# A change to a kernel

A Trainium2 kernel in raw Bass. Each change is traced through the code before it is run; then its result is given, and at the end why.

## The inputs

From the reference program:

~~~python
D_MODEL = 1024
BATCH = 1
SEQ = 256
DEPTH = 2
HEAD_DIM = 64
A_HEADS = D_MODEL // (4 * HEAD_DIM)
B_HEADS = D_MODEL // (2 * HEAD_DIM)
C_HEADS = D_MODEL // HEAD_DIM
A_QK = A_HEADS * 2 * HEAD_DIM
A_VW = A_HEADS * 2 * HEAD_DIM
B_W = B_HEADS * HEAD_DIM
C_W = C_HEADS * HEAD_DIM
EVEN_SPLITS = (A_QK, 2 * A_QK, 2 * A_QK + A_VW, 2 * A_QK + A_VW + B_W,
               2 * A_QK + A_VW + 2 * B_W, 2 * A_QK + A_VW + 3 * B_W)
EVEN_IN = 2 * A_QK + A_VW + 3 * B_W + B_HEADS
EVEN_OUT = A_VW + B_W
N_GROUPS = 4
N_EXPERTS = 8
TOP_K = 2
D_EXPERT = D_MODEL // 2
ROPE_THETA = 10000.0
Q_BLOCK = 128
RMS_EPS = 1e-6
FORGET_BIAS = 3.0
MAX_POS_OFFSET = 1024
kernel_name = 'hybrid_diff_fox_stickbreak_hmoe'
_drawn_inputs = setup_inputs
def setup_inputs(seed: int = 0) -> dict:
    key = jax.random.key(seed)
    ks = jax.random.split(key, 32)
    f32 = jnp.float32
    def nrm(k, shape, s):
        return jax.random.normal(k, shape, f32) * s
    n_even = (DEPTH + 1) // 2
    n_odd = DEPTH // 2
    D = D_MODEL
    positions = (jnp.arange(SEQ, dtype=jnp.int32)[None, :]
                 + jax.random.randint(ks[2], (BATCH, 1), 0, MAX_POS_OFFSET, dtype=jnp.int32))
    return {
        'x': nrm(ks[0], (BATCH, SEQ, D), 1.0),
        'c': nrm(ks[1], (BATCH, D), 1.0),
        'positions': positions,
        'mod_w': nrm(ks[3], (DEPTH, D, 6 * D), 0.5 * D ** -0.5),
        'mod_b': nrm(ks[4], (DEPTH, 6 * D), 0.02),
        'norm1_g': 1.0 + nrm(ks[5], (DEPTH, D), 0.02),
        'norm2_g': 1.0 + nrm(ks[6], (DEPTH, D), 0.02),
        'ev_w_in': nrm(ks[7], (n_even, D, EVEN_IN), D ** -0.5),
        'ev_b_f': FORGET_BIAS + nrm(ks[8], (n_even, B_HEADS), 0.5),
        'ev_qn_a': 1.0 + nrm(ks[9], (n_even, HEAD_DIM), 0.02),
        'ev_kn_a': 1.0 + nrm(ks[10], (n_even, HEAD_DIM), 0.02),
        'ev_lam': nrm(ks[11], (n_even, 4, HEAD_DIM), 0.1),
        'ev_subln_g': 1.0 + nrm(ks[12], (n_even, 2 * HEAD_DIM), 0.02),
        'ev_qn_b': 1.0 + nrm(ks[13], (n_even, HEAD_DIM), 0.02),
        'ev_kn_b': 1.0 + nrm(ks[14], (n_even, HEAD_DIM), 0.02),
        'ev_w_out': nrm(ks[15], (n_even, EVEN_OUT, D), EVEN_OUT ** -0.5),
        'od_w_in': nrm(ks[16], (n_odd, D, 3 * C_W), D ** -0.5),
        'od_w_out': nrm(ks[17], (n_odd, C_W, D), C_W ** -0.5),
        'moe_w_gr': nrm(ks[18], (DEPTH, D, N_GROUPS), D ** -0.5),
        'moe_b_gr': nrm(ks[19], (DEPTH, N_GROUPS), 0.01),
        'moe_w_er': nrm(ks[20], (DEPTH, N_GROUPS, D, N_EXPERTS), D ** -0.5),
        'moe_b_er': nrm(ks[21], (DEPTH, N_GROUPS, N_EXPERTS), 0.01),
        'moe_w1': nrm(ks[22], (DEPTH, N_GROUPS, N_EXPERTS, D, D_EXPERT), D ** -0.5),
        'moe_w3': nrm(ks[23], (DEPTH, N_GROUPS, N_EXPERTS, D, D_EXPERT), D ** -0.5),
        'moe_w2': nrm(ks[24], (DEPTH, N_GROUPS, N_EXPERTS, D_EXPERT, D), D_EXPERT ** -0.5),
    }
def setup_inputs(seed=0):
    import zlib
    import numpy as np
    out = dict(_drawn_inputs(seed))
    spreads = {}
    factors = {'norm1_g': 6.726,
     'norm2_g': 3.399,
     'ev_qn_a': 8.0,
     'ev_kn_a': 8.0,
     'ev_lam': 2.701,
     'ev_subln_g': 8.0,
     'ev_qn_b': 8.0,
     'ev_kn_b': 8.0,
     'moe_b_gr': 8.0,
     'moe_b_er': 6.251}
    for name, (base, spread) in spreads.items():
        noise = np.random.default_rng([zlib.crc32(name.encode()), seed]).standard_normal(out[name].shape)
        drawn = base * np.exp(spread * noise) if base else spread * noise
        out[name] = __import__('jax').numpy.asarray(drawn.astype(out[name].dtype))
    for name, factor in factors.items():
        out[name] = (out[name] * factor).astype(out[name].dtype)
    return out
~~~

## The kernel

This version passes the check below. Parts that the changes do not touch are left out, as marked.

~~~python
import math
from contextlib import ExitStack
import numpy as np
import concourse.bass as bass
from concourse import mybir
ALU = mybir.AluOpType
ACT = mybir.ActivationFunctionType
F32 = mybir.dt.float32
I32 = mybir.dt.int32
AX_X = mybir.AxisListType.X
P = 128
D = 1024
T = 256
TT = T // P
KC = D // P
DEPTH = 2
HD = 64
NHH = 16
GROUPS = 4
EXPERTS = 8
NE = GROUPS * EXPERTS
# ... lines 22 to 24 left out
SEATS = 32
ROUNDS = T // SEATS
QUADS = NE // 4
COL = 512
RING = 6
IN_UNITS = 6
OUT_UNITS = D // COL
FIRST, GATE1, SECOND, GATE2, NEXT, HIGH = range(6)
MOD_ROWS = ((0, 1), (2,), (3, 4), (5,), (0, 1), (0, 1))
# ... lines 34 to 52 left out
    return [i for i, part in LATE_PARTS[l].get(step, []) if part == 1]
EXPERT_SLOTS = RING + 2
LATE_SUMS_BANK = 5
# ... lines 56 to 62 stand in the diff
LAST_UNITS = list(range(12)) + [u for u in range(12) if u not in ALONE]
LAG = (2, 3)
SECOND_AT = 8
# ... lines 66 to 90 left out
FAR = -1e30
# ... lines 92 to 142 left out
        self.eng, self.sem, self.n, self.more = eng, sem, 0, 0
    def link(self, ins):
        self.n += 1
        ins.then_inc(self.sem, 1)
        self.eng.wait_ge(self.sem, self.n + self.more)
class Machine:
    pass
def allocate(nc, ctx):
    m = Machine()
    def sb(name, shape, dt=F32):
        return ctx.enter_context(nc.sbuf_tensor(name, shape, dt))
    def sem(name):
        return ctx.enter_context(nc.semaphore(name))
    m.bank = [ctx.enter_context(nc.psum_tensor(f"bank{i}", [P, COL], F32)) for i in range(8)]
# ... lines 157 to 165 left out
    m.hT = m.tokens[:, TT * D:TT * D + KC * T].rearrange("p (k t) -> p k t", k=KC)
    m.h = sb("h", [P, TT, D])
    m.gate1 = m.work[:, 4 * COL:6 * COL]
# ... lines 169 to 172 left out
    m.shift = sb("shift", [P, KC])
    m.next_scale = sb("next_scale", [P, KC])
    m.next_shift = sb("next_shift", [P, KC])
    m.region = sb("region", [P, 7 * D + SPARE])
# ... lines 177 to 183 left out
    m.sel = m.region[:, D + FE:D + FE + TT * P].rearrange("p (t s) -> p t s", t=TT)
# ... lines 185 to 197 left out
    m.tmp = m.work[:, 6 * COL:7 * COL]
# ... lines 199 to 211 left out
    m.upper = sb("upper", [P, P])
    m.above = sb("above", [P, P])
    m.ones = sb("ones", [P, T])
    m.pick = sb("pick", [P, 2, P])
    m.hot = sb("hot", [P, 4])
# ... lines 217 to 220 left out
    m.iota = sb("iota", [P, T])
# ... lines 222 to 235 left out
    m.cum_k = m.h[:, 1, 0:T]
    m.log_f2 = m.h[:, 1, T:2 * T].rearrange("p (t h) -> p t h", t=TT)
    m.f_part = m.h[:, 1, 2 * T:3 * T]
    m.sq_sum = sb("sq_sum", [P, 8])
    m.rstd = sb("rstd", [P, 8])
    m.low = sb("low", [P, NHH, TT])
    m.row_sum = sb("row_sum", [P, NHH, TT])
    m.row_inv = sb("row_inv", [P, NHH, TT])
# ... lines 244 to 250 stand in the diff
    m.sent = sb("sent", [P, TT, NE])
    m.weight = sb("weight", [P, NE])
    m.rank = sb("rank", [P, TT, NE + 4])
    m.most = sb("most", [P, 1])
    m.rounds_f = sb("rounds_f", [P, ROUNDS])
    m.over = sb("over", [P, ROUNDS])
    m.over_i = sb("over_i", [P, ROUNDS], I32)
    m.ring_full = [sem(f"ring_full{i}") for i in range(EXPERT_SLOTS)]
    m.alone_full = sem("alone_full")
    m.low_full = [sem(f"low_full{i}") for i in range(2)]
    m.last_full = sem("last_full")
    m.apart_full = sem("apart_full")
    m.lead_full = sem("lead_full")
    m.ring_used = sem("ring_used")
    m.mod_used = sem("mod_used")
    m.got = {n: sem(f"got_{n}") for n in ("x", "c", "small", "mod_cols", "late_cols", "gate_b", "router")}
    m.stored = sem("stored")
# ... lines 268 to 281 stand in the diff
        for path in ("first", "more"):
            if l and path == "first":
# ... lines 284 to 295 stand in the diff
    if path == "first":
        eng.wait_ge(m.ring_used, l * (LAYER_UNITS - EXPERT_UNITS) + PE_UNITS[l] + units + QUAD_UNITS * n)
    else:
        eng.wait_ge(m.moe[l, path]["used"], units + QUAD_UNITS * n)
def expert_unit(m, a, l, quad, u, halves=False):
    which, rest = divmod(u, 4)
    w = a[("moe_w1", "moe_w3", "moe_w2")[which]][l]
# ... lines 303 to 318 left out
def program_sync(sp, m, a, out):
# ... lines 320 to 357 left out
    for l in range(DEPTH):
        g0 = l * LAYER_UNITS + PE_UNITS[l]
        for u in range(0 if l else RING, DENSE_UNITS[l]):
            if l and u <= RING:
                i = EXPERT_UNITS - len(ALONE) - EXPERT_SLOTS + (u + 1 if u else 0)
                sp.wait_ge(m.ring_used, released(l - 1, i))
# ... lines 364 to 367 left out
            if l == 0 and u == GATE_LOADS_AT:
                sp.wait_ge(m.s["gate_b_clear"], 1)
                load_gate_b(sp, m, a, 0)
            if l == 0 and u == COL_LOADS_AT:
                for layer, group in LATE_COLS:
                    load_mod_cols(sp, m, a, layer, group, m.got["late_cols"])
# ... lines 374 to 380 stand in the diff
        def expert_load(i, quad, u, halves=False, lo=0):
            slot = expert_slot(l, i)
            tile, source = unit_tile(m.slots[slot], u, halves), expert_unit(m, a, l, quad, u, halves)
# ... lines 384 to 391 left out
        def apart_loads():
            sp.dma_start(m.apart.unsqueeze(1), expert_unit(m, a, l, QUADS - 1, ALONE[1])).then_inc(m.apart_full, 16)
            sp.dma_start(m.shared.unsqueeze(1), expert_unit(m, a, l, QUADS - 1, SHARED)[:, :, 0:2 * D]).then_inc(
                m.apart_full, 16)
        for i in range(PAIR_UNITS):
# ... lines 397 to 408 left out
            if i == ALONE_AT[l]:
                sp.wait_ge(m.s["sums_added"], l + 1)
                sp.wait_ge(m.s["row_made"], 4 * l + 2)
# ... lines 412 to 415 left out
        with sp.Fori(1, LAST_PAIR) as d:
            for i in range(PAIR_UNITS):
                sp.wait_ge(m.ring_used, g0 + i - EXPERT_SLOTS + 1 + PAIR_UNITS * d)
                expert_load(i, 2 * d + i // QUAD_UNITS, i % QUAD_UNITS)
        s = m.moe[l, "more"]
        sp.wait_ge(m.s["over_ready"], l + 1)
        with sp.If(sp.value_load(m.over_i[0:1, 1:2]) > 0):
            sp.wait_ge(m.ring_used, g0 + PAIR_UNITS * LAST_PAIR)
            with sp.Fori(1, ROUNDS) as r:
                with sp.Fori(0, QUADS) as quad:
                    n = (r - 1) * QUADS + quad
                    for u in range(QUAD_UNITS):
                        if u >= RING:
                            sp.wait_ge(s["used"], QUAD_UNITS * n + u - RING + 1)
# ... lines 430 to 436 stand in the diff
    rows = out.rearrange("b (t p) d -> p (b t) d", p=P)
    for i in range(OUT_UNITS * TT):
        half, t = divmod(i, TT)
        cols = slice(half * COL, (half + 1) * COL)
        sp.wait_ge(m.s["y1_ready" if t else "y_ready"], half + 1)
        sp.dma_start(rows[:, t, cols], m.x[:, t, cols]).then_inc(m.stored, 16)
    sp.wait_ge(m.stored, 16 * OUT_UNITS * TT)
IN_ORDER = [[0, 1, 2, 3, 4, 5], [0, 2, 4, 1, 3, 5]]
def program_pool(pool, m):
    done, step = m.s["consts"], m.pool_step
    def mask(tile, pattern, mult, op, fill, base=0):
        return pool.affine_select(out=tile, in_=tile, compare_op=op, fill=fill, base=base,
                                  pattern=pattern, channel_multiplier=mult)
    pool.memset(m.eps[:, :], EPS).then_inc(m.s["eps_ready"], 1)
    pool.memset(m.ident[:, :], 0.0).then_inc(step, 1)
    for i in range(2):
        pool.memset(m.first_b[i][:, :], 0.0).then_inc(m.s["first_b_clear"], 1)
    pool.memset(m.ones[:, :], 1.0).then_inc(done, 1)
# ... lines 455 to 469 left out
    for lo in (0, 2 * P):
# ... lines 471 to 476 left out
    for b in range(4):
        ins = mask(m.pick[:, b % 2, :], [[0, P]], 1, ALU.not_equal, 1.0, base=-32 * b)
# ... lines 479 to 496 left out
    for lo, base in ((0, -1), (P, P - 1), (2 * P, -1)):
# ... lines 498 to 507 left out
    for half in range(2):
# ... lines 509 to 542 left out
    lo, second = MOD_ROWS[group][0], int(group == SECOND)
# ... lines 544 to 552 left out
def program_tensor(pe, m):
    s, bank = m.s, m.bank
# ... lines 555 to 558 left out
    def mod_products(l, group, e):
# ... lines 560 to 568 left out
        for k in range(rows * e, rows * e + rows):
            for i in range(8 // rows):
                j, first, end = (i, k == 0, k == KC - 1) if rows == 2 else (2 * (k % 2) + i, k < 2, k >= KC - 2)
# ... lines 572 to 607 left out
    def mod_row(l, group, half):
# ... lines 609 to 613 left out
        if group == GATE1 and half == 1:
            pe.wait_ge(s["row_ready"], 4 * l + 1)
        picked, rows = (m.ones[:, 0:P], m.gate_sum[:, half * COL:(half + 1) * COL]) if by_dve else (m.pick[:, half, :], m.part[:, :])
        pe.matmul(bank[row_bank(group, half)][:, :], picked, rows, start=True, stop=True).then_inc(s["row_made"], 1)
# ... lines 618 to 624 left out
    def products(b, t, w, ks, cols=COL):
        for k in ks:
            last = pe.matmul(bank[b][:, 0:cols], m.hT[:, k, t * P:(t + 1) * P], w[:, k, :],
                             start=(k == 0), stop=(k == KC - 1))
        return last
    def forget_gates():
        pe.wait_ge(m.got["small"], 16 * SMALL_LOADS)
        for k in range(KC):
# ... lines 633 to 645 stand in the diff
        pe.matmul(bank[7][:, 16:24], m.upper[:, :], f0, start=True, stop=True)
        pe.matmul(bank[7][:, 24:32], m.ones[:, 0:P], f0, start=True, stop=False)
        pe.matmul(bank[7][:, 24:32], m.upper[:, :], f1, start=False, stop=True)
# ... lines 649 to 655 stand in the diff
        done = TT * IN_UNITS * l
        if l == 0 and i < LOW_ITEMS and 0 in parts:
            pe.wait_ge(m.low_full[u], 16)
        if parts[-1 if l == 0 and i < LOW_ITEMS else 0] == (l == 0 and i < LOW_ITEMS):
            full(l, IN_AT[l][u])
        if 0 in parts:
            if i >= EARLY_ITEMS + 2:
                pe.wait_ge(s["proj_copied"], done + i - 1)
            elif i >= 4:
                pe.wait_ge(s["proj_copied"], done + i - 3)
# ... lines 666 to 725 left out
        last = {}
        for t, lo, n in ((0, 0, P), (1, P, T)):
# ... lines 728 to 735 left out
        for half in range(2):
# ... lines 737 to 745 left out
    def mix_values(w, n):
        pe.wait_ge(s["pT_copied"], n + 1)
        out, wide = (w * 2 * HD, 2 * HD) if w < 4 else ((w - 4) * HD + COL, HD)
        half, lo = divmod(out, COL)
# ... lines 750 to 760 left out
    def mix_pair(j):
# ... lines 762 to 765 left out
        for t, lo, n in ((0, 0, T), (1, P, P)):
            for i in range(2):
                w = 2 * j + i
                ins = pe.matmul(out[64 * i:64 * i + 64, lo:lo + n], m.v[:, t, w * HD:(w + 1) * HD],
                                m.pT4[w % 4][:, t * T:t * T + n], start=(t == 0), stop=(t == 1),
                                skip_group_check=True, tile_position=(0, 64 * i))
                if t == 1:
                    ins.then_inc(s["pv_done"], 1)
# ... lines 774 to 781 left out
    def project_out(l, half, i):
# ... lines 783 to 787 left out
            pe.wait_ge(s["oT_copied"], 2 * TT + TT)
        if half == 0 and i >= 2:
            pe.wait_ge(s["out_moved"], 8 * l + i - 1)
# ... lines 791 to 796 stand in the diff
            chunk = m.mixed[:, k, :] if l == 1 and half == 0 else m.hT[:, 4 * half + k, :]
            last = pe.matmul(bank[out_bank(half, i)][:, :], chunk[:, t * P:(t + 1) * P],
                             w[:, k, u * COL:(u + 1) * COL], start=(k == 0), stop=(k == 3))
        last.then_inc(s["out_done"] if i < 3 else m.ring_used, 1)
# ... lines 801 to 854 left out
    def turn_rows(l):
        pe.wait_ge(s["bias_ready"], l + 1)
        pe.wait_ge(s["part_ready"], PARTS[l][GATE2])
        for t in range(TT):
            pe.wait_ge(s["x_added"], TT * 2 * l + t + 1)
# ... lines 860 to 862 left out
    def route(l):
        for t in range(TT):
# ... lines 865 to 867 left out
            for k in range(KC):
                last = pe.matmul(b, m.hT[:, k, t * P:(t + 1) * P], m.r_w[:, l, k, :], start=(k == 0), stop=(k == KC - 1),
                                 skip_group_check=True)
        last.then_inc(s["routed"], 1)
        mod_row(l, GATE2, 0)
        for b in range(4, 8):
            half, t = divmod(b - 4, 2)
            last = pe.matmul(bank[b][:, :], m.ident[:, :], m.x[:, t, half * COL:(half + 1) * COL],
                             start=True, stop=False, skip_group_check=True)
# ... lines 877 to 905 stand in the diff
                                     start=(k == 0), stop=(k == KC - 1),
                                     skip_group_check=True, tile_position=(0, 32 * j))
# ... lines 908 to 914 stand in the diff
        pe.wait_ge(e["hid_ready"], n + 1)
        for c in range(FC):
            last = pe.transpose(bank[2][:, c * P:(c + 1) * P], m.hid[:, c:FE:FC], m.ident[:, :])
        last.then_inc(e["turned"], 1)
        pe.wait_ge(e["turned_copied"], 2 * n + 2)
        for c in range(FC):
# ... lines 921 to 927 left out
            for half in range(2):
# ... lines 929 to 932 left out
                for j in range(4):
                    w = weights(8 + c, j * D + half * COL) if halves else weights(8 + j, c * D + half * COL)
                    last = pe.matmul(bank[half][32 * j:32 * j + 32, :], m.hidT[:, c, 32 * j:32 * j + 32], w,
                                     start=(c == 0), stop=(c == FC - 1),
                                     skip_group_check=True, tile_position=(0, 32 * j))
# ... lines 938 to 941 left out
        for half in range(2):
# ... lines 943 to 948 left out
    def experts(l):
# ... lines 950 to 952 left out
        def two_quads(d, last):
            for par in range(2):
                quad, final = 2 * d + par, last and par == 1
# ... lines 956 to 1030 left out
def pair_bank(j):
    return (6, 6, 7, 7, 4, 4, 5, 1)[j]
def out_bank(half, i):
    return 6 + i % 2 if half == 0 or i < 2 else i - 2
def mod_bank(group):
    return (2, 2, 3, 3, 3, 2)[group]
def first_bank(half):
    return 5 if half else 3
def late_bank(group):
    return {FIRST: 0, SECOND: LATE_SUMS_BANK, GATE2: 3}[group]
def cols_bank(l, group):
    if group == SECOND:
        return LATE_SUMS_BANK if l else 3
    return 2
def modulation(m, n):
    return (m.next_scale, m.next_shift) if n == 2 else (m.scale, m.shift)
# ... lines 1047 to 1061 left out
    lo = k % 4 * P
# ... lines 1063 to 1066 left out
    lo = k % 2 * T
# ... lines 1068 to 1073 left out
def program_scalar(act, m, a):
    s, bank = m.s, m.bank
# ... lines 1076 to 1079 left out
        chain.link(fn(out, x, ACT.Ln, scale=1.0 / n, bias=m.eps[:, 0:1]))
# ... lines 1081 to 1112 left out
    def modulate(n, ks=range(4)):
# ... lines 1114 to 1117 left out
        scale, shift = modulation(m, n)
# ... lines 1119 to 1124 left out
        group, half = GATE1 if i < 2 else GATE2, i % 2
        row = m.gate1 if i < 2 else m.gate2
        act.copy(row[:, half * COL:(half + 1) * COL], bank[row_bank(group, half)][:, :]).then_inc(s["row_ready"], 1)
    def copy_item(l, i):
        u, half = divmod(i, 2)
        wait_item(act, m, s["proj_done"], l, u, half)
        b, group = bank[proj_bank(i)], u // 3
        if u % 3 == 2:
            act.copy(m.v[:, half, group * COL:(group + 1) * COL], b[:, :]).then_inc(s["proj_copied"], 1)
        elif l == 0:
            j = 4 * group + i % EARLY_ITEMS
            if j >= 2:
                act.wait_ge(s["qk_normed"], j - 1)
            act.copy(m.raw[j % 2][:, :], b[:, :]).then_inc(s["proj_copied"], 1)
        else:
            out = m.qk[:, 2 * group + u % 3, 2 * half:2 * half + 2, :]
            act.copy(out, b[:, :].rearrange("p (c t) -> p c t", c=2)).then_inc(s["proj_copied"], 1)
    def root8(n):
        act.wait_ge(s["var8_ready"], n + 1)
        inverse_root(m.sq_sum[:, :], m.rstd[:, :], HD if n < 8 else 2 * HD).then_inc(s["rstd8_done"], 1)
    def copy_qk(j):
        act.wait_ge(s["qk_turned"], j + 1)
        t = j % 2
        act.copy(m.qk[:, j // 2, :, t * P:(t + 1) * P],
                 bank[turn_bank(j)][:, :].rearrange("p (c t) -> p c t", c=4)).then_inc(s["qk_copied"], 1)
    def project_early(l):
# ... lines 1151 to 1157 stand in the diff
                copy_qk(i - 3)
            if l == 0 and i < 4:
                root8(i)
# ... lines 1161 to 1255 left out
    def quad_of_experts(l, path, n):
        e = m.moe[l, path]
        act.wait_ge(e["gathered"], GATHERS * n + 2)
        for k in range(4, KC):
            fn(m.seated[:, k, :], bank[3][:, (k - 4) * P:(k - 3) * P], ACT.Identity, scale=m.scale[:, k:k + 1],
               bias=m.shift[:, k:k + 1]).then_inc(e["seated_act"], 1)
        wait_used(act, m, l, path, n, 4)
        fn(m.silu[:, :], bank[0][:, :], ACT.Silu).then_inc(e["silu_done"], 1)
        act.wait_ge(e["turned"], n + 1)
        act.copy(m.back[:, :, :], bank[3][:, 0:TT * P].rearrange("p (t s) -> p t s", t=TT)).then_inc(
            e["turned_copied"], 1)
# ... lines 1267 to 1307 left out
    for half in range(OUT_UNITS):
# ... lines 1309 to 1313 left out
def wide(ap, n):
    return ap.unsqueeze(2).to_broadcast([*ap.shape, n])
def each(ap, n):
    return ap.unsqueeze(1).to_broadcast([ap.shape[0], n, ap.shape[1]])
def program_vector(dve, m):
    s, bank = m.s, m.bank
    chain = Chain(dve, m.dve_step)
    link = chain.link
    tt, ts, stt = dve.tensor_tensor, dve.tensor_scalar, dve.scalar_tensor_tensor
# ... lines 1323 to 1340 left out
    def mod_part(l, group):
# ... lines 1342 to 1357 left out
        for lo in (0, 64):
            if (lo == 0) == (group == GATE1):
                ins = tt(out[lo:lo + 64, :], b[lo:lo + 64, :], m.gate_b[lo:lo + 64, :], ALU.add)
            else:
                ins = dve.tensor_copy(out[lo:lo + 64, :], b[lo:lo + 64, :])
            ins.then_inc(s["part_ready"], 1)
    def sum_mods(l, group, e):
# ... lines 1365 to 1367 left out
        for i in range(4):
# ... lines 1369 to 1373 left out
            if k == 0:
                ins = ts(total, w, c, None, ALU.mult)
            else:
                ins = stt(total, w, c, total, ALU.mult, ALU.add)
# ... lines 1378 to 1383 left out
            dve.sem_inc(s["cols_summed"], 1)
    def sum_next(j, n):
        for j in range(j, j + n):
# ... lines 1387 to 1393 left out
            if k == 0:
                ins = ts(total, w, c, None, ALU.mult)
            else:
                ins = stt(total, w, c, total, ALU.mult, ALU.add)
# ... lines 1398 to 1408 left out
        dve.sem_inc(s["gates_summed"], 1)
    def mod_cols(l, group):
        dve.wait_ge(s["cols_made"], 2 * l + 1 + (group == SECOND))
        dve.wait_ge(m.got["late_cols"], 16 * 2 * len(LATE_COLS))
        shift, scale = MOD_ROWS[group]
# ... lines 1414 to 1426 left out
    def first_half(half):
# ... lines 1428 to 1430 left out
        if half:
            dve.wait_ge(s["cols_made"], 1)
        else:
            dve.wait_ge(s["low_made"], 2)
            dve.wait_ge(chain.sem, chain.n)
        made = bank[first_bank(half)][:, 0:8].rearrange("p (k i) -> p k i", i=2)
        ks = slice(4 * half, 4 * half + 4)
        link(stt(m.scale[:, ks], made[:, :, 1], 1.0, m.norm_g[:, 0, 0, ks], ALU.add, ALU.mult))
        ready = s["cols_ready" if half else "low_ready"]
        dve.tensor_copy(m.shift[:, ks], made[:, :, 0]).then_inc(ready, 1)
        dve.wait_ge(ready, 1)
        modulate(0, range(4 * half + 2, 4 * half + 4))
    def modulate(n, ks=range(4, KC)):
        scale, shift = modulation(m, n)
        for out, k in turned_pieces(m, ks):
            dve.wait_ge(s["hT_turned"], TT * n + TT)
            ts(out, turned_at(bank, n, k, None), scale[:, k:k + 1], shift[:, k:k + 1],
               ALU.mult, ALU.add).then_inc(s["hT_dve"], 1)
# ... lines 1449 to 1469 stand in the diff
        raw, t, which = m.raw[i % 2], i % TT, i // TT
        tmp, out = m.tmp, m.normed[i % 2]
        dve.wait_ge(s["proj_copied"], (i if i < 4 else i + EARLY_ITEMS - 4) + 1)
        link(tt(tmp[:, :], raw[:, :], raw[:, :], ALU.mult))
        dve.tensor_reduce(m.sq_sum[:, :], heads(tmp[:, :], 8), AX_X, ALU.add).then_inc(s["var8_ready"], 1)
        dve.wait_ge(s["rstd8_done"], i + 1)
        link(tt(heads(tmp[:, :], 8), heads(raw[:, :], 8), wide(m.rstd[:, :], HD), ALU.mult))
        if i >= 2:
            dve.wait_ge(s["qk_turned"], i - 1)
        g = each(m.head_g[:, which, :], 8)
        if which >= 2:
            tt(heads(out[:, :], 8), heads(tmp[:, :], 8), g, ALU.mult).then_inc(s["qk_normed"], 1)
            dve.wait_ge(s["qk_normed"], i + 1)
# ... lines 1483 to 1522 left out
        for t, lo, n in ((0, 0, P), (1, P, T)):
# ... lines 1524 to 1544 left out
        dve.sem_inc(s["cols_summed"], 1)
# ... lines 1546 to 1570 left out
    def sum_squares():
        for t in range(TT):
            dve.wait_ge(s["o_squared"], t + 1)
            ins = dve.tensor_reduce(m.sq_sum[:, 4 * t:4 * t + 4], heads(m.normed[t][:, :], 4), AX_X, ALU.add)
# ... lines 1575 to 1583 left out
    def break_stick(hh):
        b = hh % 2
        z, sp, arg, keep, kept = bank[b][:, 0:ATT], m.sc[b][:, :], m.normed[b][:, 0:ATT], m.tmp, m.tmp2
# ... lines 1587 to 1594 left out
        stt(arg, z, SCALE, kept, ALU.mult, ALU.add).then_inc(s["sb_arg"], 1)
        dve.wait_ge(s["sb_arg"], hh + 1)
    def attend_odd():
# ... lines 1598 to 1605 left out
        add_out(1, 0, 3)
        mod_part(1, GATE2)
        scale_router(1)
# ... lines 1609 to 1615 stand in the diff
        t, u = divmod(i, OUT_UNITS)
        cols = slice(u * COL, (u + 1) * COL)
        wait_out(l, half, i)
        dve.wait_ge(s["row_ready"], 4 * l + 2)
        tt(m.tmp[:, :], bank[out_bank(half, i)][:, :], m.gate1[:, cols], ALU.mult).then_inc(s["out_moved"], 1)
        dve.wait_ge(s["out_moved"], 8 * l + 4 * half + i + 1)
        ins = tt(m.x[:, t, cols], m.x[:, t, cols], m.tmp[:, :], ALU.add)
        if half == 1 and u == OUT_UNITS - 1:
            ins.then_inc(s["x_added"], 1)
        else:
            link(ins)
    def add_first_half(l):
# ... lines 1628 to 1637 stand in the diff
            dve.tensor_copy(rows_turned(m, t, half),
                            bank[2 * (1 - t) + half][:, :].rearrange("p (k t) -> p k t", k=4)).then_inc(s["hT_dve"], 1)
    def first_of(x, best, n, out, tmp):
        link(tt(tmp, x, wide(best, n), ALU.is_equal))
        link(tt(tmp, tmp, m.weight[:, 0:n].unsqueeze(1).to_broadcast([P, TT, n]), ALU.mult))
        link(dve.tensor_reduce(m.rs[:, 7, :], tmp, AX_X, ALU.max))
# ... lines 1644 to 1650 stand in the diff
        logits = m.logits
        for t in range(TT):
            stt(logits[:, t, :], bank[2][:, LOGITS * t:LOGITS * (t + 1)], m.rstd[:, t:t + 1], m.bias, ALU.mult,
                ALU.add).then_inc(s["logits_moved"], 1)
        dve.wait_ge(s["logits_moved"], TT * (l + 1))
# ... lines 1656 to 1679 stand in the diff
        link(ts(rs[:, 5, :], gap, 1.0, None, ALU.add))
# ... lines 1681 to 1710 stand in the diff
        dve.wait_ge(e["turned"], n + 1)
        dve.tensor_copy(m.hidT[:, :, :], bank[2][:, :].rearrange("p (c s) -> p c s", c=FC)).then_inc(
            e["turned_copied"], 1)
        for half in range(OUT_UNITS):
            if half == 0:
                dve.wait_ge(e["y_half"], n + 1)
            else:
                wait_used(dve, m, l, path, n, 12)
            cols = slice(half * COL, (half + 1) * COL)
            tt(m.y_seat[:, cols], bank[half][:, :], m.gate2[:, cols], ALU.mult).then_inc(e["y_copied"], 1)
# ... lines 1721 to 1728 stand in the diff
            with dve.Fori(1, ROUNDS) as r:
                seats = m.iota[:, bass.ds(SEATS * r, SEATS)]
                seat_tokens(m.moe[l, "more"], slice(0, 4), seats)
                with dve.Fori(0, QUADS) as quad:
                    quad_of_experts(l, "more", (r - 1) * QUADS + quad, quad, (r - 1) * (QUADS + 1) + quad + 1, seats)
                dve.wait_ge(m.moe[l, "more"]["sel_made"], (QUADS + 1) * r)
            seat_tokens(m.moe[l, "more"], slice(8 * LAST_PAIR, 8 * LAST_PAIR + 4), m.iota[:, 0:SEATS])
            dve.wait_ge(m.moe[l, "more"]["sel_made"], (ROUNDS - 1) * (QUADS + 1) + 1)
        with dve.Fori(2 * LAST_PAIR, QUADS) as quad:
            quad_of_experts(l, "first", quad + QUADS * l, quad, quad + (QUADS + 1) * l + 1, m.iota[:, 0:SEATS])
        for half in range(OUT_UNITS):
            dve.wait_ge(m.moe[l, "end"], half + 1)
            for t in range(TT if l + 1 < DEPTH else 1):
                ins = dve.tensor_copy(m.x[:, t, half * COL:(half + 1) * COL], bank[4 + 2 * half + t][:, :])
                if l + 1 == DEPTH:
                    ins.then_inc(s["y_ready"], 1)
                elif half == OUT_UNITS - 1:
                    ins.then_inc(s["x_added"], 1)
                else:
                    link(ins)
    dve.wait_ge(s["c_act_done"], 1)
    dve.tensor_copy(m.c_wide[:, :, :], wide(m.c_act[:, :], 32)).then_inc(s["c_ready"], 1)
    for l in range(DEPTH):
        norm_first_tile(2 * l)
        if l == 0:
# ... lines 1754 to 1759 stand in the diff
        else:
            modulate(2 * l)
        if l == 0:
# ... lines 1763 to 1826 left out
~~~

## The check

Each version is built for the chip and then run in the instruction-level simulator with its race detector on. The run must end, and the outputs must be finite and agree with the reference within bounds. A version can fail by a data race, a semaphore race, a deadlock, NaN or inf, wrong values, a read of memory that it has not written, or a refusal by the build. The simulator fills memory that was never written with NaN and refuses most reads of bytes that still belong to an earlier tile. The race detector takes semaphore waits and drains, with what follows from them, as order. Queue order serves between TensorE's matmuls and transposes, except in the row-tile case below; on another engine it does not order a compute instruction's write after an earlier compute instruction's read, whatever the distance. It also counts as data races, when nothing orders them, two engines on one PSUM bank and 32-partition quadrant, reads included; two matmuls from different row tiles of one tiling mode into one bank and quadrant; and two Pool instructions in which different Q7 cores both read or both write the same 16 partitions, the cores being counted from each operand's start partition. A wait on an engine's compute instruction covers its earlier compute instructions. Most reads of SBUF or PSUM bytes last written under another tensor's name are refused, padding included.

## Change 1, to the kernel above

~~~diff
--- before.py
+++ after.py
@@ -56,7 +56,8 @@
 PAIR_UNITS = 24
 LEAD_CHUNKS = 2
 LEAD = LEAD_CHUNKS * FE
-GATHERS = 2 + 4
+GATHERS = 2
+GATHER_AHEAD = 5
 LAST_PAIR = QUADS // 2 - 1
 ALONE = (6, 7)
 SHARED = 5
@@ -244,7 +245,9 @@
     m.r_w = sb("r_w", [P, DEPTH, KC, LOGITS])
     m.r_b = sb("r_b", [1, DEPTH, LOGITS])
     m.g_pick = sb("g_pick", [P, 3, TT, GROUPS])
-    m.e_pick = sb("e_pick", [P, 4, TT, NE])
+    m.e_hot = sb("e_hot", [P, 2, TT, NE])
+    m.restart = sb("restart", [P, TT, NE + 1])
+    m.e_run = m.region[:, 0:4 * TT * (NE + 1)].rearrange("p (i t n) -> p i t n", i=4, t=TT)
     m.r_arg = sb("r_arg", [P, TT, GROUPS + 1])
     m.rs = sb("rs", [P, 9, TT])
     m.gate = sb("gate", [P, TT, NE])
@@ -268,14 +271,14 @@
     m.dve_step = sem("dve_step")
     m.act_step = sem("act_step")
     m.pool_step = sem("pool_step")
-    names = """low_part low_made low_ready first_b_clear consts eps_ready gate_b_clear f_clear f_pick_ready f_turned f_copied rows_ready c_act_done c_ready part_ready gates_summed cols_summed sums_added cols_made cols_ready row_made row_ready
+    names = """low_part low_made low_ready first_b_clear consts eps_ready gate_b_clear f_clear f_pick_ready forget_pe forget_dve rows_ready c_act_done c_ready part_ready gates_summed cols_summed sums_added cols_made cols_ready row_made row_ready
         rstd_done h0_ready h1_ready hT_turned hT_dve hT_act
-        proj_done proj_copied var8_ready rstd8_done qk_normed qk_turned qk_copied f_out f_abs  f_ln f_ready cum_done cum_copied
+        proj_done proj_copied var8_ready rstd8_done qk_normed qk_turned qk_copied f_ln f_ready cum_copied
         ang_ready trig_done lam_ready lam_exp
         scored sc_moved sc_ready prob_done w_ready p_turned pT_copied pv_done o_squared o_ready oT_turned oT_copied
         out_done out_moved x_added carry_ready sb_soft sb_arg sb_exp
         router_scaled bias_made bias_ready logits_moved
-        x_placed routed r_arg_ready r_exp h_chunked sent_ready ranked over_ready y_ready y1_ready"""
+        x_placed routed r_arg_ready r_exp h_chunked sent_ready ranked over_ready y_ready y1_ready more_loaded"""
     m.s = {n: sem(n) for n in names.split()}
     m.moe = {}
     for l in range(DEPTH):
@@ -284,12 +287,11 @@
                 m.moe[l, path] = m.moe[0, path]
                 continue
             m.moe[l, path] = {n: sem(f"{n}_{path}{l}") for n in (
-                "sel_made", "gate_made", "gathered", "seated_dve", "seated_act", "silu_done", "hid_ready", "turned", "turned_copied",
+                "sel_made", "gate_made", "gathered", "lead_used", "seated_dve", "seated_act", "silu_done", "hid_ready", "turned", "turned_copied",
                 "y_half", "y_copied")}
         for i in range(RING):
             m.moe[l, "more"][f"full{i}"] = sem(f"more_full{i}_{l}")
         m.moe[l, "more"]["used"] = sem(f"more_used_{l}")
-        m.moe[l, "more"]["quads"] = sem(f"more_quads_{l}")
         m.moe[l, "end"] = sem(f"moe_end_{l}")
     return m
 def wait_used(eng, m, l, path, n, units):
@@ -374,7 +376,7 @@
             if l == 0 and u == ROUTER_LOADS_AT:
                 router_loads(sp, m, a)
         def lead_loads():
-            sp.wait_ge(m.moe[l, "first"]["gathered"], GATHERS * (QUADS * l + 1))
+            sp.wait_ge(m.moe[l, "first"]["lead_used"], 4 * (QUADS * l + 1))
             for i in range(EXPERT_SLOTS, QUAD_UNITS):
                 tile, source = unit_tile(m.slots[expert_slot(l, i)], i), expert_unit(m, a, l, 0, i)
                 sp.dma_start(tile[:, :, 0:LEAD], source[:, :, 0:LEAD]).then_inc(m.lead_full, 16)
@@ -430,7 +432,7 @@
                         sp.dma_start(unit_tile(m.slots[u % RING], u), expert_unit(m, a, l, quad, u)).then_inc(
                             s[f"full{u % RING}"], 16)
                     sp.wait_ge(s["used"], QUAD_UNITS * (n + 1))
-                    sp.sem_inc(s["quads"], 1)
+                    sp.sem_inc(m.s["more_loaded"], 1)
         for i in range(PAIR_UNITS * LAST_PAIR, EXPERT_UNITS - len(ALONE)):
             sp.wait_ge(m.ring_used, released(l, i - EXPERT_SLOTS))
             expert_load(i, i // QUAD_UNITS, unit_at(i), i // QUAD_UNITS == QUADS - 1)
@@ -633,13 +635,13 @@
             j = k % 4
             last = pe.matmul(bank[7][32 * j:32 * j + 32, P:P + T], m.f_wide[:, k, :], m.hT[:, k, :],
                              start=(k < 4), stop=(k >= 4), skip_group_check=True, tile_position=(0, 32 * j))
-        last.then_inc(s["f_turned"], 1)
+        last.then_inc(s["forget_pe"], 1)
     def forget_turns():
-        pe.wait_ge(s["f_copied"], 1)
+        pe.wait_ge(s["forget_dve"], 1)
         pe.wait_ge(s["f_pick_ready"], 1)
         for t in range(TT):
             last = pe.matmul(bank[7][:, 8 * t:8 * t + 8], m.f_part[:, t * P:(t + 1) * P], m.f_pick, start=True, stop=True)
-        last.then_inc(s["f_out"], 1)
+        last.then_inc(s["forget_pe"], 1)
     def forget_sums():
         pe.wait_ge(s["f_ready"], 2)
         f0, f1 = m.log_f[:, 0, :], m.log_f[:, 1, :]
@@ -649,7 +651,7 @@
         f0, f1 = m.log_f2[:, 0, :], m.log_f2[:, 1, :]
         pe.matmul(bank[7][:, 128:256], f0, m.upper[:, :], start=True, stop=True)
         pe.matmul(bank[7][:, 256:384], f0, m.ones[:, 0:P], start=True, stop=False)
-        pe.matmul(bank[7][:, 256:384], f1, m.upper[:, :], start=False, stop=True).then_inc(s["cum_done"], 1)
+        pe.matmul(bank[7][:, 256:384], f1, m.upper[:, :], start=False, stop=True).then_inc(s["forget_pe"], 1)
     def project_item(l, i, parts=(0, 1)):
         u, half = divmod(i, 2)
         slot = DENSE_AT[l][IN_AT[l][u]][0]
@@ -791,6 +793,14 @@
         if half == 1 and i < 2:
             pe.wait_ge(s["out_moved"], 8 * l + 3 + i)
         w = slot_tall(m, slot)
+        if half == 1 and i == 3:
+            for lo in (0, T):
+                for k in range(4):
+                    last = pe.matmul(bank[out_bank(half, i)][:, lo:lo + T], m.hT[:, 4 + k, t * P:(t + 1) * P],
+                                     w[:, k, u * COL + lo:u * COL + lo + T], start=(k == 0), stop=(k == 3),
+                                     skip_group_check=True)
+                last.then_inc(m.ring_used if lo else s["out_done"], 1)
+            return
         for k in range(4):
             if l == 1 and half == 1 and i == 0 and k != 1:
                 pe.wait_ge(s["oT_copied"], 3 * TT + (1, 1, 2, 3)[k])
@@ -877,29 +887,37 @@
         last.then_inc(s["x_placed"], 1)
         pe.wait_ge(s["logits_moved"], TT * (l + 1))
         mod_row(l, GATE2, 1)
-        pe.wait_ge(s["sent_ready"], l + 1)
-        pe.matmul(bank[1][:, 0:2 * NE], m.above[:, :], m.sent[:, :, :], start=True, stop=False, skip_group_check=True)
-        pe.matmul(bank[1][:, NE:2 * NE], m.ones[:, 0:P], m.sent[:, 0, :], start=False, stop=True,
-                  skip_group_check=True).then_inc(s["ranked"], 1)
+        for i in range(2):
+            pe.wait_ge(s["sent_ready"], 3 * l + i + 1)
+            pe.matmul(bank[1][:, 0:2 * NE], m.above[:, :], m.e_hot[:, i, :, :], start=(i == 0), stop=False,
+                      skip_group_check=True)
+            last = pe.matmul(bank[1][:, NE:2 * NE], m.ones[:, 0:P], m.e_hot[:, i, 0, :], start=False, stop=(i == 1),
+                             skip_group_check=True)
+        last.then_inc(s["ranked"], 1)
+        pe.wait_ge(s["sent_ready"], 3 * l + 3)
         pe.matmul(bank[0][:, 3 * P:3 * P + NE], m.ones[:, 0:P], m.sent[:, 0, :], start=True, stop=False,
                   skip_group_check=True)
         pe.matmul(bank[0][:, 3 * P:3 * P + NE], m.ones[:, 0:P], m.sent[:, 1, :], start=False, stop=True,
                   skip_group_check=True).then_inc(s["ranked"], 1)
     def quad_of_experts(e, n, seats_made, weights, landed, used, halves=False, end=None, end_fill=0, lead_fill=0):
         pe.wait_ge(e["sel_made"], seats_made)
-        for k in range(KC):
-            for t in range(TT):
-                last = pe.matmul(bank[2 + k // 4][:, (k % 4) * P:(k % 4 + 1) * P],
-                                 m.h[:, t, k * P:(k + 1) * P], m.sel[:, t, :],
-                                 start=(t == 0), stop=(t == TT - 1), skip_group_check=True)
-            if k % 4 == 3:
-                last.then_inc(e["gathered"], 1)
+        def gather(ks):
+            for k in ks:
+                for t in range(TT):
+                    last = pe.matmul(bank[2 + k // 4][:, (k % 4) * P:(k % 4 + 1) * P],
+                                     m.h[:, t, k * P:(k + 1) * P], m.sel[:, t, :],
+                                     start=(t == 0), stop=(t == TT - 1), skip_group_check=True)
+                if k % 4 == 3:
+                    last.then_inc(e["gathered"], 1)
+        gather(range(GATHER_AHEAD))
         for which in range(2):
             for j in range(4):
                 landed(4 * which + j)
             for k in range(KC):
-                if which == 0 and k % 4 == 0:
-                    pe.wait_ge(e["seated_act" if k else "seated_dve"], 4 * n + 4)
+                if which == 0 and k == LEAD_CHUNKS:
+                    gather(range(GATHER_AHEAD, KC))
+                if which == 0:
+                    pe.wait_ge(e["seated_act" if k >= 4 else "seated_dve"], 4 * n + k % 4 + 1)
                 for j in range(4):
                     last = pe.matmul(bank[which][32 * j:32 * j + 32, :], m.seated[:, k, 32 * j:32 * j + 32],
                                      weights(4 * which + j, k * FE),
@@ -908,7 +926,7 @@
                     if k == KC - 1:
                         last.then_inc(used, 1)
                     if which == 0 and k == LEAD_CHUNKS - 1:
-                        last.then_inc(e["gathered"], 1)
+                        last.then_inc(e["lead_used"], 1)
         pe.wait_ge(e["gate_made"], n + 1)
         for t in range(TT):
             pe.transpose(bank[3][:, t * P:(t + 1) * P], m.sel_gate[:, t, :], m.ident[:, :])
@@ -1151,7 +1169,7 @@
         for i in range(EARLY_ITEMS):
             copy_item(l, i)
             if l == 0 and i == 1:
-                act.wait_ge(s["f_abs"], 1)
+                act.wait_ge(s["forget_dve"], 2)
                 chain.link(fn(m.f_t[:, 1], m.f_t[:, 1], ACT.Exp, scale=-1.0))
                 fn(m.f_t[:, 1], m.f_t[:, 1], ACT.Ln, bias=1.0).then_inc(s["f_ln"], 1)
             if i >= 3 and l == 0:
@@ -1449,21 +1467,21 @@
     def heads(ap, n):
         return ap.rearrange("p (h e) -> p h e", h=n)
     def copy_forget():
-        dve.wait_ge(s["f_turned"], 1)
-        dve.tensor_copy(m.f_part, bank[7][:, P:P + T]).then_inc(s["f_copied"], 1)
+        dve.wait_ge(s["forget_pe"], 1)
+        dve.tensor_copy(m.f_part, bank[7][:, P:P + T]).then_inc(s["forget_dve"], 1)
     def forget():
-        dve.wait_ge(s["f_out"], 1)
+        dve.wait_ge(s["forget_pe"], 2)
         z, e, neg = m.f_t[:, 0], m.f_t[:, 1], m.f_t[:, 2]
         link(tt(z, heads(bank[7][:, 0:16], 2), each(m.f_b[:, :], TT), ALU.add))
         link(ts(neg, z, -1.0, None, ALU.mult))
-        tt(e, z, neg, ALU.max).then_inc(s["f_abs"], 1)
+        tt(e, z, neg, ALU.max).then_inc(s["forget_dve"], 1)
         dve.wait_ge(s["f_ln"], 1)
         link(stt(m.log_f[:, :, :], z, 0.0, e, ALU.min, ALU.subtract))
         dve.wait_ge(s["rows_ready"], 1)
         for lo in (0, 64):
             dve.tensor_copy(m.log_f2[:, :, lo:lo + 8], m.log_f[:, :, :]).then_inc(s["f_ready"], 1)
     def forget_sums():
-        dve.wait_ge(s["cum_done"], 1)
+        dve.wait_ge(s["forget_pe"], 3)
         ts(m.cum_q[:, :, :], heads(bank[7][:, 16:32], 2), 1.0 / SCALE, None, ALU.mult).then_inc(s["cum_copied"], 1)
         ts(m.cum_k, bank[7][:, P:P + T], -1.0 / SCALE, None, ALU.mult).then_inc(s["cum_copied"], 1)
     def norm_qk(i):
@@ -1609,7 +1627,7 @@
         copy_bias(1)
     def wait_out(l, half, i):
         if i < 3:
-            dve.wait_ge(s["out_done"], 6 * l + 3 * half + i + 1)
+            dve.wait_ge(s["out_done"], 7 * l + 3 * half + i + 1)
         else:
             wait_dense(dve, m, l, OUT_AT[l][half])
     def add_out(l, half, i):
@@ -1628,10 +1646,24 @@
         for i in range(3):
             add_out(l, 0, i)
     def add_attention(l):
-        for t in range(TT):
-            for u in range(OUT_UNITS):
-                add_out(l, 1, OUT_UNITS * t + u)
-            dve.wait_ge(s["x_added"], TT * 2 * l + t + 1)
+        for i in range(3):
+            add_out(l, 1, i)
+            if i == 1:
+                dve.wait_ge(s["x_added"], TT * 2 * l + 1)
+        b = bank[out_bank(1, 3)]
+        for lo in (0, T):
+            if lo == 0:
+                dve.wait_ge(s["out_done"], 7 * l + 7)
+            else:
+                wait_out(l, 1, 3)
+            cols = slice(COL + lo, COL + lo + T)
+            link(tt(m.tmp[:, lo:lo + T], b[:, lo:lo + T], m.gate1[:, cols], ALU.mult))
+            ins = tt(m.x[:, 1, cols], m.x[:, 1, cols], m.tmp[:, lo:lo + T], ALU.add)
+            if lo:
+                ins.then_inc(s["x_added"], 1)
+            else:
+                link(ins)
+        dve.wait_ge(s["x_added"], TT * 2 * l + 2)
         for t in range(TT):
             dve.wait_ge(s["hT_turned"], TT * (2 * l + 1) + t + 1)
             half = 1 - t
@@ -1644,7 +1676,14 @@
         link(tt(out, tmp, wide(m.rs[:, 7, :], n), ALU.is_equal))
     def by_group(ap):
         return ap.rearrange("p t (g e) -> p t g e", g=GROUPS)
+    def flat(ap):
+        return ap.rearrange("p t n -> p (t n)")
+    def first_of_run(x, run, met, hot):
+        link(dve.tensor_tensor_scan(flat(run), flat(m.restart), flat(x), 4.0 * FAR, ALU.add, ALU.max))
+        link(tt(met, run, wide(run[:, :, NE], NE + 1), ALU.is_equal))
+        tt(hot, met[:, :, 1:NE + 1], met[:, :, 0:NE], ALU.subtract).then_inc(s["sent_ready"], 1)
     def route(l):
+        link(dve.memset(m.e_run[:, 0, :, 0:1], 2.0 * FAR))
         dve.wait_ge(s["routed"], l + 1)
         dve.wait_ge(s["rstd_done"], 2 * l + 2)
         dve.wait_ge(s["bias_ready"], l + 1)
@@ -1656,24 +1695,34 @@
         gl, el = logits[:, :, 0:GROUPS], logits[:, :, GROUPS:LOGITS]
         rs, shift, gap = m.rs, m.r_arg[:, :, 0:GROUPS], m.r_arg[:, :, GROUPS]
         g_hot, g_tmp, bar = (m.g_pick[:, i] for i in range(3))
-        e_log, hot1, hot2, tmp = (m.e_pick[:, i] for i in range(4))
+        hot1, hot2 = (m.e_hot[:, i] for i in range(2))
+        e_pad, run1, run2, met = (m.e_run[:, i] for i in range(4))
+        e_log = e_pad[:, :, 1:NE + 1]
         link(dve.tensor_reduce(rs[:, 0, :], gl, AX_X, ALU.max))
         tt(shift, gl, wide(rs[:, 0, :], GROUPS), ALU.subtract).then_inc(s["r_arg_ready"], 1)
         first_of(gl, rs[:, 0, :], GROUPS, g_hot, g_tmp)
         link(ts(bar, g_hot, -FAR, FAR, ALU.mult, ALU.add))
         link(tt(by_group(e_log), by_group(el), bar.unsqueeze(3).to_broadcast([P, TT, GROUPS, EXPERTS]), ALU.add))
-        link(dve.tensor_reduce(rs[:, 2, :], e_log, AX_X, ALU.max))
-        first_of(e_log, rs[:, 2, :], NE, hot1, tmp)
+        first_of_run(e_pad, run1, met, hot1)
+        dve.wait_ge(s["sent_ready"], 3 * l + 1)
         link(stt(e_log, hot1, FAR, e_log, ALU.mult, ALU.add))
-        link(dve.tensor_reduce(rs[:, 3, :], e_log, AX_X, ALU.max))
-        first_of(e_log, rs[:, 3, :], NE, hot2, tmp)
+        first_of_run(e_pad, run2, met, hot2)
+        dve.wait_ge(s["sent_ready"], 3 * l + 2)
         tt(m.sent[:, :, :], hot1, hot2, ALU.add).then_inc(s["sent_ready"], 1)
-        tt(gap, rs[:, 3, :], rs[:, 2, :], ALU.subtract).then_inc(s["r_arg_ready"], 1)
-        dve.wait_ge(s["sent_ready"], l + 1)
+        tt(gap, run2[:, :, NE], run1[:, :, NE], ALU.subtract).then_inc(s["r_arg_ready"], 1)
+        dve.wait_ge(s["sent_ready"], 3 * l + 3)
         dve.wait_ge(s["ranked"], 2 * l + 1)
         counts = bank[1][:, 0:TT * NE].rearrange("p (t n) -> p t n", t=TT)
         link(stt(m.rank[:, :, 0:NE], counts, 1.0, m.sent[:, :, :], ALU.add, ALU.mult))
         seat_tokens(m.moe[l, "first"], slice(0, 4), m.iota[:, 0:SEATS])
+        dve.wait_ge(s["ranked"], 2 * l + 2)
+        link(dve.tensor_reduce(m.most[:, :], bank[0][:, 3 * P:3 * P + NE], AX_X, ALU.max))
+        link(tt(m.over[:, :], m.most[:, 0:1].to_broadcast([P, ROUNDS]), m.rounds_f[:, :], ALU.is_gt))
+        dve.tensor_copy(m.over_i[:, :], m.over[:, :]).then_inc(s["over_ready"], 1)
+        dve.wait_ge(s["over_ready"], l + 1)
+    def weigh_gates(l):
+        rs, shift, gap = m.rs, m.r_arg[:, :, 0:GROUPS], m.r_arg[:, :, GROUPS]
+        hot1, hot2 = (m.e_hot[:, i] for i in range(2))
         dve.wait_ge(s["r_exp"], l + 1)
         link(dve.tensor_reduce(rs[:, 1, :], shift, AX_X, ALU.add))
         link(dve.reciprocal(rs[:, 1, :], rs[:, 1, :]))
@@ -1681,30 +1730,32 @@
         link(dve.reciprocal(rs[:, 5, :], rs[:, 5, :]))
         link(tt(rs[:, 5, :], rs[:, 5, :], rs[:, 1, :], ALU.mult))
         link(tt(rs[:, 6, :], gap, rs[:, 5, :], ALU.mult))
-        link(tt(tmp, hot1, wide(rs[:, 5, :], NE), ALU.mult))
+        link(tt(hot1, hot1, wide(rs[:, 5, :], NE), ALU.mult))
         link(tt(m.gate[:, :, :], hot2, wide(rs[:, 6, :], NE), ALU.mult))
-        link(tt(m.gate[:, :, :], m.gate[:, :, :], tmp, ALU.add))
-        dve.wait_ge(s["ranked"], 2 * l + 2)
-        link(dve.tensor_reduce(m.most[:, :], bank[0][:, 3 * P:3 * P + NE], AX_X, ALU.max))
-        link(tt(m.over[:, :], m.most[:, 0:1].to_broadcast([P, ROUNDS]), m.rounds_f[:, :], ALU.is_gt))
-        dve.tensor_copy(m.over_i[:, :], m.over[:, :]).then_inc(s["over_ready"], 1)
-        dve.wait_ge(s["over_ready"], l + 1)
+        link(tt(m.gate[:, :, :], m.gate[:, :, :], hot1, ALU.add))
     def seat_tokens(e, experts_of, seats):
         rank = m.rank[:, :, experts_of]
         tt(m.sel[:, :, :].rearrange("p t (j s) -> p t j s", j=4),
            seats.unsqueeze(1).unsqueeze(1).to_broadcast([P, TT, 4, SEATS]),
            rank.unsqueeze(3).to_broadcast([P, TT, 4, SEATS]), ALU.is_equal).then_inc(e["sel_made"], 1)
-    def quad_of_experts(l, path, n, quad, seats_made, seats):
-        e = m.moe[l, path]
-        dve.wait_ge(e["sel_made"], seats_made)
+    def place_gates(e, quad):
         gate = m.gate[:, :, bass.ds(4 * quad, 4)]
         tt(m.sel_gate[:, :, :].rearrange("p t (j s) -> p t j s", j=4),
            m.sel[:, :, :].rearrange("p t (j s) -> p t j s", j=4),
            gate.unsqueeze(3).to_broadcast([P, TT, 4, SEATS]), ALU.mult).then_inc(e["gate_made"], 1)
+    def quad_of_experts(l, path, n, quad, seats_made, seats, first=False):
+        e = m.moe[l, path]
+        dve.wait_ge(e["sel_made"], seats_made)
+        if not first:
+            place_gates(e, quad)
         dve.wait_ge(e["gathered"], GATHERS * n + 1)
         for k in range(4):
             ts(m.seated[:, k, :], bank[2][:, k * P:(k + 1) * P], m.scale[:, k:k + 1], m.shift[:, k:k + 1],
                ALU.mult, ALU.add).then_inc(e["seated_dve"], 1)
+        if first:
+            weigh_gates(l)
+            place_gates(e, quad)
+            dve.wait_ge(s["row_ready"], 4 * (l + 1))
         dve.wait_ge(e["silu_done"], n + 1)
         wait_used(dve, m, l, path, n, 8)
         tt(m.hid[:, :], m.silu[:, :], bank[1][:, :], ALU.mult).then_inc(e["hid_ready"], 1)
@@ -1721,8 +1772,8 @@
         dve.wait_ge(e["gate_made"], n + 1)
         seat_tokens(e, bass.ds(4 * quad + 4, 4), seats)
     def experts(l):
-        dve.wait_ge(s["row_ready"], 4 * (l + 1))
-        with dve.Fori(0, 2 * LAST_PAIR) as quad:
+        quad_of_experts(l, "first", QUADS * l, 0, (QUADS + 1) * l + 1, m.iota[:, 0:SEATS], True)
+        with dve.Fori(1, 2 * LAST_PAIR) as quad:
             quad_of_experts(l, "first", quad + QUADS * l, quad, quad + (QUADS + 1) * l + 1, m.iota[:, 0:SEATS])
         with dve.If(dve.value_load(m.over_i[0:1, 1:2]) > 0):
             dve.wait_ge(m.moe[l, "first"]["sel_made"], 2 * LAST_PAIR + (QUADS + 1) * l + 1)
@@ -1754,6 +1805,8 @@
             dve.wait_ge(s["consts"], CONSTS)
             link(ts(m.weight[:, :], m.iota[:, 0:NE], -1.0, float(NE + 1), ALU.mult, ALU.add))
             link(dve.memset(m.rank[:, :, NE:NE + 4], 0.0))
+            link(dve.memset(m.restart[:, :, :], 0.0))
+            link(dve.memset(m.restart[:, :, 0:1], 4.0 * FAR))
             first_gains()
             for half in range(2):
                 first_half(half)
~~~

### Trace

1. Hunks in order.
 - Constants: `GATHERS` goes from 6 to 2; `GATHER_AHEAD = 5` is new.
 - Tiles: `e_pick` is replaced by `e_hot`, `restart` and `e_run` (264 columns of `m.region`).
 - Semaphores: `f_turned`, `f_out` and `cum_done` become `forget_pe`. `f_copied` and `f_abs` become `forget_dve`. `quads` becomes `more_loaded`, and `lead_used` is new.
 - SP: `lead_loads` waits on `lead_used`; the more path increments `more_loaded`.
 - PE `project_out`, half 1, i 3: split into two 256-column groups in `bank[out_bank(1, 3)]`, with one more `out_done`.
 - PE `route`: the rank sums are taken from `e_hot` in two steps in bank 1, `sent_ready` 3 per layer.
 - PE `quad_of_experts`: gathers are split 5 + 3, with `seated_*` waits per chunk.
 - ACT: the exp waits on `forget_dve` 2.
 - DVE: forget waits, `wait_out` factor 7, `add_attention` split in two, `first_of_run`, `weigh_gates` moved into a peeled first quad, and memsets of `restart`.

2. Space and semaphore count. `e_pick` took 4·2·32·4 = 1024 bytes. `e_hot` takes 512 and `restart` 264, so space shrinks. Semaphores change by −5 +3 (names), −2 (`quads`), +3 (`lead_used` for first0, more0, more1), which is −1 in total.

3. Forget chain. PE increments `forget_pe` to 1, DVE copies and raises `forget_dve` to 1, PE waits for 1 and raises `forget_pe` to 2, DVE waits for 2 and raises `forget_dve` to 2, and ACT waits for 2. PE's third increment comes after `f_ready` 2. Could PE's wait for `forget_dve` 1 be met by the other increment? DVE's second one follows `forget_pe` 2, which PE issues after that wait. Each semaphore has one incrementing engine and a strict alternation.

4. `lead_used`. The PE increments at `which == 0 and k == 1`, four j's, so 4 per quad. SP waits for `4 * (QUADS * l + 1)`: 4 for l = 0 and 36 for l = 1. Layer 0 leaves 32 and the first quad of layer 1 makes 36, on the shared "first" dictionary. The counts agree.

5. `project_out`, half 1, i 3. `out_bank(1, 3)` evaluates `6 + i % 2 if half == 0 or i < 2 else i - 2`, giving 1, so both groups write bank 1. The loop `for lo in (0, T)` writes `bank[...][:, lo:lo + T]`, four matmuls each. After lo = 0: `last.then_inc(m.ring_used if lo else s["out_done"], 1)` raises `out_done`. The four lo = 256 matmuls follow at once; no wait stands between.
 Do the second group's `start=True` clears harm the first? They clear bits, not data, and the first group is complete, so the values stay.

6. The consumer. `out_done` per layer is 3 (half 0) + 3 (half 1, i 0..2) + 1 = 7. DVE for lo = 0: `dve.wait_ge(s["out_done"], 7 * l + 7)`, for l = 0 the value 7. That value is raised by the last matmul of lo = 0. DVE then runs `tt(m.tmp[:, lo:lo + T], b[:, lo:lo + T], m.gate1[:, cols], ALU.mult)` with `b = bank[out_bank(1, 3)]`, so it reads bank 1, columns 0..255, all 128 partitions.
 Is that read ordered against the PE writes to columns 256..511 of bank 1? PE's only waits are before `w = slot_tall(m, slot)`, so nothing makes it wait for the DVE read. DVE waits for the second group only in the next trip, through `wait_out(l, 1, 3)`, after the first read. In between, PE writes bank 1, quadrants 0 to 3, and DVE reads bank 1, quadrants 0 to 3.
 Are disjoint columns enough? The Trainium skill, in the page on PSUM, says that a bank within a partition is a separate RAM, that a TensorE write and a VectorE read on one bank and quadrant collide even at disjoint columns, and that guarding must be by bank and quadrant. The check counts this pair as a data race. In the old code DVE read bank 1 only after the `ring_used` increment of the whole item, so the pair was ordered. The wait is too early in both layers.

7. Scan in `route`. `restart` is −4e30 at n = 0 and 0 elsewhere; the pad is −2e30. At t = 0: max(−4e30 − 4e30, −2e30) = −2e30. At t = 1 the carried maximum plus −4e30 lies below −2e30, so the pad wins again. Masked groups sit near −1e30, above the pad. `run` never falls, so `met[1:] − met[:-1]` is one at the first maximum only. The flattened row has 66 elements in both operands. `restart` is written with links at l = 0 before use. `e_run`'s former contents under `region` are in left-out lines, which print no layout.

8. Rank sums. The PE waits are 3l + 1, 3l + 2 and 3l + 3; DVE increments come from hot1, hot2 and `sent`. The bank 1 group has `start=(i == 0)` over columns 0..63 once, then accumulates. `ranked` becomes 2l + 1, then 2l + 2. `hot1` is overwritten in `weigh_gates` after `ranked` 2l + 1 has been waited for.

9. Gathers. k = 0..3 go to bank 2, with `gathered` 2n + 1; k = 4 goes to bank 3; k = 5..7 go to bank 3 after chunk 1, with 2n + 2. DVE reads bank 2 while PE writes banks 3 and 0: different banks. ACT reads bank 3 after 2n + 2. PE waits `seated_act` up to 4n + 4 before transposing into bank 3. DVE's read of bank 0 for `m.most` comes before `seated_dve` 4n + 1 through links, so PE's bank 0 products follow it.

10. Peeled quad. `weigh_gates` uses `link` outside the `Fori`, so the Python counter stays right. The loop from 1 to 6 keeps n and `seats_made`. `row_ready` 4(l + 1) is now waited for before `m.gate2` is read. The row banks for GATE2 and the start of PE `experts` are left out, so the order of ACT's row copy against PE cannot be read there.

11. Weighing. Steps 3, 4 and 7 to 9 close. Step 6 stands without any left-out line: PE writes columns 256..511 of bank 1 while DVE, released by `out_done` 7l + 7, may read columns 0..255 of the same bank and quadrants, with no wait either way. The missing order exists on every schedule and is first met in layer 0's attention output, before routing and experts. The values would be finite and right in a plain model, so the race detector is what should report it. The forecast is a data race by PSUM bank conflict.

Verdict before the run: it fails with a data race (chance of passing: 4 in 100).

### Result

The version failed with a data race.

~~~text
PsumBankConflict: PSUM bank conflict (core 0): DVE READ(bank1) and the earlier PE WRITE(bank1) both use PSUM bank 1, partitions 0-31, and nothing orders them: the earlier instruction is PE instruction #484 and engine DVE is only synchronized with PE instructions through #480.
Prior Instruction I-1605 :  PE Matmult out=[dt.float32@bank1_set+256:[[512, 128], [1, 256]]] in=[dt.float32@ring_set+16128:[[24576, 128], [1, 256]], dt.float32@tokens_set+3968:[[4096, 128], [1, 128]]] start_tensor_calc=False stop_tensor_calc=True tile_size=(128, 128) tile_position=(0, 0)  update:S[ring_used]++1
Current Instruction I-5250 : DVE TensorTensor wait:S[out_done]>=7 out=[dt.float32@work_set+3072:[[4096, 128], [1, 256]]] in=[dt.float32@bank1_set:[[512, 128], [1, 256]], dt.float32@work_set+2560:[[4096, 128], [1, 256]]] op=AluOpType.mult  update:S[dve_step]++1
~~~

## Trying a fix

Step 6 found this race: DVE's first half multiply, released by `out_done` at 7, reads `bank1` while PE's last matmul of the second half, I-1605, writes `bank1_set+256`; DVE is synchronized through PE #480 only, not #484. The halves need separate banks. The same hunk also drops the eighth `out_moved` increment per layer, stopping layer 1 at `8 * l + 4 * half + i + 1`.

~~~diff
--- before.py
+++ after.py
@@ -796,6 +796,8 @@
         if half == 1 and i == 3:
             for lo in (0, T):
+                if lo:
+                    pe.wait_ge(s["out_moved"], 8 * l + 5)
                 for k in range(4):
-                    last = pe.matmul(bank[out_bank(half, i)][:, lo:lo + T], m.hT[:, 4 + k, t * P:(t + 1) * P],
+                    last = pe.matmul(bank[out_bank(half, 0 if lo else i)][:, lo:lo + T], m.hT[:, 4 + k, t * P:(t + 1) * P],
                                      w[:, k, u * COL + lo:u * COL + lo + T], start=(k == 0), stop=(k == 3),
                                      skip_group_check=True)
@@ -1651,6 +1653,6 @@
             if i == 1:
                 dve.wait_ge(s["x_added"], TT * 2 * l + 1)
-        b = bank[out_bank(1, 3)]
         for lo in (0, T):
+            b = bank[out_bank(1, 0 if lo else 3)]
             if lo == 0:
                 dve.wait_ge(s["out_done"], 7 * l + 7)
@@ -1658,5 +1660,10 @@
                 wait_out(l, 1, 3)
             cols = slice(COL + lo, COL + lo + T)
-            link(tt(m.tmp[:, lo:lo + T], b[:, lo:lo + T], m.gate1[:, cols], ALU.mult))
+            ins = tt(m.tmp[:, lo:lo + T], b[:, lo:lo + T], m.gate1[:, cols], ALU.mult)
+            if lo:
+                ins.then_inc(s["out_moved"], 1)
+                dve.wait_ge(s["out_moved"], 8 * l + 8)
+            else:
+                link(ins)
             ins = tt(m.x[:, 1, cols], m.x[:, 1, cols], m.tmp[:, lo:lo + T], ALU.add)
             if lo:
~~~

The second half now goes to bank 6, where item 0 of half 1 was read before `out_moved` reached 8l + 5, so PE and DVE no longer meet in bank 1. The eighth increment restores the counts of layer 1. The main risks are a use of bank 6 in left-out lines, and the unseen order of the GATE2 row copies against the peeled first quad. Neither takes space, and passing looks somewhat more likely than not. Chance of passing: 66 in 100.

The patched version passed the check.

The pass confirms that the two halves no longer share a bank and that the counts of layer 1 close; the patched version was not run on a chip. The patch cures the fault and keeps the split. It gives up a little freedom of PE, which now waits for `out_moved` at 8l + 5 before the second half. The restored `out_moved` increment was not tested alone. That bank 6 is idle there rested on left-out lines.

## Why change 1 failed

The deciding rule is that two engines on one PSUM bank and 32-partition quadrant need an order, even at disjoint columns. The check applies it, and the Trainium skill's page on PSUM states it. Before the change the same item raised only `ring_used`, after its last matmul, and `wait_out` waited for that through `wait_dense`, so the whole item was written before DVE read any of it.

The second fault follows another rule: a wait for an absolute count holds only while every earlier trip adds its full share. `8 * l` in the `out_moved` waits assumes eight increments a layer, and `add_out` for i = 3 had supplied one of them.

A chip would be harmed where the accesses overlap: the PSUM page reports `PSUM_COLLISION` (status 1004) and wrong data for colliding readers.

The trace in hindsight. The forecast was right. Step 6 decided it, with the right bank, semaphore value and rule.

Step 11 is false in "The values would be finite and right in a plain model". The split `add_attention` links its multiplies and drops one `out_moved` increment, so layer 0 gives at most 4 + 3 = 7. In layer 1 the first `add_out` makes 8 and waits for `8 * l + 4 * half + i + 1` = 9: a hang by the count, which no run showed, since the race stopped the run first. No step looks at `out_moved`. The patched version restores the increment and waits for `8 * l + 8`.

Steps 7 and 10 left `region`'s former contents and the GATE2 row copy to left-out lines; the patched version keeps both as the change made them, and it passed the simulator.

To carry over. When one PSUM result is split so that a consumer starts on the first part, check that the parts lie in different banks or quadrants, or that waits order the consumer's access and the producer's later writes, and recount every semaphore that the replaced helper incremented.
